# A change to a kernel

A Trainium2 kernel in Tile for eight cores. Each change is traced through the code before it is run; then its result is given, and at the end why.

## The inputs

From the reference program:

~~~python
D_MODEL = 1024
BATCH = 1
SEQ = 256
DEPTH = 1
HGRN_HEADS = 8
HGRN_DK = D_MODEL // HGRN_HEADS
HGRN_DV = D_MODEL // HGRN_HEADS
HGRN_CHUNK = 64
MOBA_HEADS = 8
MOBA_HD = D_MODEL // MOBA_HEADS
MOBA_BLOCK = 256
MOBA_TOPK = 3
MOBA_QCHUNK = 16
ROPE_THETA = 10000.0
D_FF = ((8 * D_MODEL + 3 * 256 - 1) // (3 * 256)) * 256
N_PROJ = 2 * HGRN_HEADS * HGRN_DK + 2 * HGRN_HEADS * HGRN_DV + 3 * MOBA_HEADS * MOBA_HD + 2 * D_MODEL
DN_ALPHA = (2.0 * DEPTH) ** 0.25
DN_BETA = (8.0 * DEPTH) ** -0.25
LN_EPS = 1e-5
RMS_EPS = 1e-6
kernel_name = 'hybrid_hgrn2_moba_deepnorm'
_drawn_inputs = setup_float32
def setup_float32(seed: int = 0) -> dict:
    key = jax.random.key(0)
    ks = jax.random.split(key, 16)
    def nrm(k, shape, scale):
        return jax.random.normal(k, shape, jnp.float32) * scale
    d_a = HGRN_HEADS * HGRN_DV
    d_b = MOBA_HEADS * MOBA_HD
    return {
        'x': nrm(ks[0], (BATCH, SEQ, D_MODEL), 1.0),
        'w_in': nrm(ks[1], (DEPTH, D_MODEL, N_PROJ), D_MODEL ** -0.5),
        'lb_logits': nrm(ks[2], (DEPTH + 1, HGRN_HEADS * HGRN_DK), 0.1),
        'hgrn_norm_w': 1.0 + nrm(ks[3], (DEPTH, d_a), 0.02),
        'w_branch_a': nrm(ks[4], (DEPTH, d_a, D_MODEL), d_a ** -0.5),
        'w_branch_b': nrm(ks[5], (DEPTH, d_b, D_MODEL), d_b ** -0.5),
        'b_gate': nrm(ks[6], (DEPTH, 2 * D_MODEL), 0.1),
        'w_out': nrm(ks[7], (DEPTH, D_MODEL, D_MODEL), D_MODEL ** -0.5 * DN_BETA),
        'ln1_w': 1.0 + nrm(ks[8], (DEPTH, D_MODEL), 0.02),
        'ln1_b': nrm(ks[9], (DEPTH, D_MODEL), 0.02),
        'w_ffn_in': nrm(ks[10], (DEPTH, D_MODEL, 2 * D_FF), D_MODEL ** -0.5),
        'w_ffn_down': nrm(ks[11], (DEPTH, D_FF, D_MODEL), D_FF ** -0.5 * DN_BETA),
        'ln2_w': 1.0 + nrm(ks[12], (DEPTH, D_MODEL), 0.02),
        'ln2_b': nrm(ks[13], (DEPTH, D_MODEL), 0.02),
    }
def setup_float32(seed=0):
    import zlib
    import numpy as np
    out = dict(_drawn_inputs(seed))
    spreads = {}
    factors = {'lb_logits': 8.0,
     'hgrn_norm_w': 24.97,
     'b_gate': 7.994,
     'ln1_w': 2.88,
     'ln1_b': 2.726,
     'ln2_w': 24.012,
     'ln2_b': 22.881,
     'w_branch_b': 3.19}
    for name, (base, spread) in spreads.items():
        noise = np.random.default_rng([zlib.crc32(name.encode()), seed]).standard_normal(out[name].shape)
        drawn = base * np.exp(spread * noise) if base else spread * noise
        out[name] = jnp.asarray(drawn.astype(out[name].dtype))
    for name, factor in factors.items():
        out[name] = (out[name] * factor).astype(out[name].dtype)
    return out
def setup_inputs():
    return {k: jnp.asarray(v).astype(jnp.bfloat16) for k, v in setup_float32(0).items()}
~~~

## The kernel

This version passes the check below.

~~~python
import numpy as np
import ml_dtypes
import concourse.bass as bass
import concourse.tile as tile
from concourse import mybir
BF = mybir.dt.bfloat16
F32 = mybir.dt.float32
A = mybir.AluOpType
AF = mybir.ActivationFunctionType
AX8 = ("core_a", "core_b", "hbm")
GROUP = [list(range(8))]
D = 1024
S = 256
NK = 8
FF = 2816
FC = FF // 8
ALPHA = 2.0 ** 0.25
LN_EPS = 1e-5
RMS_EPS = 1e-6
SCALE = 128 ** -0.5
LB_MIN = 5e-5
def input_shard_spec():
    return {
        "lb_logits": (None, AX8),
        "hgrn_norm_w": (None, AX8),
        "w_branch_a": (None, None, AX8),
        "w_branch_b": (None, None, AX8),
        "w_out": (None, None, AX8),
        "w_ffn_down": (None, AX8, None),
    }
def _rope_tables():
    half = 64
    inv = 10000.0 ** (-np.arange(half, dtype=np.float64) / half)
    ang = np.arange(S, dtype=np.float64)[None, :] * inv[:, None]
    c, s = np.cos(ang), np.sin(ang)
    t = np.concatenate([np.concatenate([c, c], 0), np.concatenate([-s, s], 0)], 1) * 128 ** -0.25
    return t.astype(ml_dtypes.bfloat16)
def _block_ones():
    i = np.arange(128) // 8
    return (i[:, None] == i[None, :]).astype(np.float32) / 1024
def kernel(tc: tile.TileContext, ins: dict, outs: list) -> None:
    nc = tc.nc
    V, SC, P, T, SY = nc.vector, nc.scalar, nc.gpsimd, nc.tensor, nc.sync
    out = outs[0]
    rope_d = nc.inline_tensor(_rope_tables(), name="rope_tab")
    bo_d = nc.inline_tensor(_block_ones(), name="blk_ones")
    with tc.sbuf_pool(name="sb", bufs=1) as sb, tc.psum_pool(name="ps", bufs=7) as pp, \
            tc.psum_pool(name="wp", bufs=1) as wpool:
        def tl(shape, dt, name):
            return sb.tile(shape, dt, name=name)
        def ps(name, dt=F32):
            n = 512 if dt == F32 else 1024
            return pp.tile([128, n], dt, name=name, tag="ps")
        xn = tl([128, 2, D], BF, "xn")
        xsrc = ins["x"][0].rearrange("(a p) d -> p a d", p=128)
        vrow = tl([32, 128], BF, "vrow")
        lrow = tl([2, 128], BF, "lrow")
        wz = tl([128, 512], BF, "wz")
        V.memset(vrow[:], 0.0)
        V.memset(wz[:], 0.0)
        SY.dma_start(out=lrow[:], in_=ins["lb_logits"][:, :])
        for a in range(2):
            SC.dma_start(out=xn[:, a, :], in_=xsrc[:, a, :])
        pid = SY.partition_id()
        wr = ins["w_in"][0].rearrange("(k p) n -> p k n", p=128)
        G_HQ, G_HF, G_HI, G_HG, G_MQ, G_MK, G_MV, G_GA, G_GB = range(9)
        wt = {}
        def load_group(g):
            t = tl([128, NK, 128], BF, f"w{g}")
            SY.dma_start(out=t[:], in_=wr[:, :, bass.ds(pid * 128 + g * 1024, 128)])
            wt[g] = t
        load_group(G_HF)
        load_group(G_HQ)
        rope = tl([128, 2, S], BF, "rope")
        load_group(G_MK)
        SY.dma_start(out=rope[:], in_=rope_d[:, :].rearrange("p (c t) -> p c t", c=2))
        load_group(G_MQ)
        SY.dma_start(out=vrow[0:8, :], in_=ins["ln1_w"][0].rearrange("(r c) -> r c", c=128))
        SY.dma_start(out=vrow[8:16, :], in_=ins["ln1_b"][0].rearrange("(r c) -> r c", c=128))
        SY.dma_start(out=vrow[16:17, :], in_=ins["hgrn_norm_w"][:, :])
        SY.dma_start(out=vrow[17:19, :],
                     in_=ins["b_gate"][0].rearrange("(g n) -> g n", g=2)[:, bass.ds(pid * 128, 128)])
        SY.dma_start(out=vrow[21:22, :], in_=ins["ln1_w"][:, bass.ds(pid * 128, 128)])
        load_group(G_HI)
        load_group(G_HG)
        load_group(G_MV)
        load_group(G_GA)
        load_group(G_GB)
        wb = {}
        def load_w(nm):
            t = tl([128, NK, 128], BF, nm + "_t")
            SY.dma_start(out=t[:], in_=ins[nm][0].rearrange("(p k) n -> p k n", k=NK))
            wb[nm] = t
        load_w("w_branch_b")
        load_w("w_branch_a")
        xown = tl([128, 2, 128], BF, "xown")
        SY.dma_start(out=xown[:], in_=xsrc[:, :, bass.ds(pid * 128, 128)])
        load_w("w_out")
        wfi = tl([128, NK, 2, FC], BF, "wfi")
        wfd = tl([128, 3, D], BF, "wfd")
        bo = tl([128, 128], F32, "bo")
        lnv = tl([128, 4, 128], BF, "lnv")
        wfsrc = ins["w_ffn_in"][0].rearrange("(k p) n -> p k n", p=128)
        def load_wfi(k, n, gate=True):
            if gate:
                SC.activation(wfi[0:1, k:k + n, 0, 0:1], wz[0:1, 0:n].unsqueeze(2), AF.Copy)
            for i in range(k, k + n):
                SY.dma_start(out=wfi[:, i], in_=wfsrc[:, i, :].rearrange("p (j f) -> p j f", j=2)
                             [:, :, bass.ds(pid * FC, FC)])
        load_wfi(0, 2, False)
        def load_wfd():
            V.memset(wfd[0:1, 0, 0:1], 0.0)
            SY.dma_start(out=wfd[:, 0:2, :], in_=ins["w_ffn_down"][0, 0:256].rearrange("(k p) n -> p k n", p=128))
            V.memset(wfd[0:1, 2, 0:1], 0.0)
            SY.dma_start(out=wfd[0:96, 2, :], in_=ins["w_ffn_down"][0, 256:352])
        def load_tail():
            V.memset(bo[0:1, 0:1], 0.0)
            SY.dma_start(out=bo[:], in_=bo_d[:, :])
            for i, nm in enumerate(("ln1_w", "ln1_b", "ln2_w", "ln2_b")):
                v = ins[nm][0].rearrange("(j c) -> j c", c=128)
                V.memset(lnv[0:1, i, 0:1], 0.0)
                SY.dma_start(out=lnv[:, i, :], in_=v.unsqueeze(0).broadcast_to([16, 8, 128]))
        ident = tl([128, 128], BF, "ident")
        P.memset(ident[:], 1.0)
        P.affine_select(out=ident[:], in_=ident[:], compare_op=A.is_equal, fill=0.0, base=0,
                        pattern=[[-1, 128]], channel_multiplier=1)
        mneg = tl([128, 128], BF, "mneg")
        P.memset(mneg[:], 0.0)
        P.affine_select(out=mneg[:], in_=mneg[:], compare_op=A.is_ge, fill=-30000.0, base=0,
                        pattern=[[-1, 128]], channel_multiplier=1)
        m01 = tl([128, 128], BF, "m01")
        P.memset(m01[:], 1.0)
        P.affine_select(out=m01[:], in_=m01[:], compare_op=A.is_ge, fill=0.0, base=0,
                        pattern=[[1, 128]], channel_multiplier=-1)
        zrow = wz[0:1, 0:128]
        cst = tl([128, 8], F32, "cst")
        P.memset(cst[:, 0:1], 0.0)
        P.memset(cst[:, 1:2], LN_EPS)
        P.memset(cst[:, 2:3], -0.5)
        P.memset(cst[:, 3:4], RMS_EPS)
        P.memset(cst[:, 4:5], 40.0)
        H = range(2)
        yaA = [tl([128, NK, 128], BF, f"yaA{h}") for h in H]
        ybA = [tl([128, NK, 128], BF, f"ybA{h}") for h in H]
        gA = [tl([128, NK, 128], BF, f"gA{h}") for h in H]
        rA = [tl([128, NK, 128], BF, f"rA{h}") for h in H]
        stA = [tl([128, NK, 2], F32, f"stA{h}") for h in H]
        rO = [tl([128, 128], BF, f"rO{h}") for h in H]
        pA = [tl([128, NK, 128], BF, f"pA{h}") for h in H]
        oA = [tl([128, D], BF, f"oA{h}") for h in H]
        shared = [t[:] for l in (yaA, ybA, gA, rA, stA, rO, pA, oA) for t in l]
        with tc.collective(replica_groups=GROUP, shared_outs=shared, sems=17) as cc:
            sems = list(cc.sems)
            def bcast(i, dst, src, **kw):
                inc = cc.remote_dma_broadcast_einops(dst, src, remote_sem=sems[i], **kw)
                cc.wait_inc(sems[i], inc, acquire=[dst])
            ET = mybir.EngineType
            man = tc.manual_schedule(engines={ET.PE, ET.Activation, ET.DVE, ET.Pool})
            man.__enter__()
            SC.preload_act_table_set("natural_log_exp_and_others")
            wps = wpool.tile([128, 512], F32, name="wps")
            def warm(n):
                for _ in range(n):
                    T.matmul(wps[:, 0:512], wz[:, 0:128], wz[:], start=True, stop=True)
            warm(6)
            xT = tl([128, NK, S], BF, "xT")
            for a in range(2):
                for q in range(2):
                    pt = ps(f"xt{a}{q}", BF)
                    for i in range(4):
                        k = 4 * q + i
                        T.transpose(pt[:, 128 * i:128 * (i + 1)], xn[:, a, 128 * k:128 * (k + 1)], ident[:])
                    dst = xT[:, 4 * q:4 * q + 4, 128 * a:128 * (a + 1)]
                    src = pt[:, 0:512].rearrange("p (k t) -> p k t", k=4)
                    if q == 0:
                        V.tensor_copy(dst, src)
                    else:
                        SC.activation(dst, src, AF.Copy)
            def projT(g, name):
                p = ps(name)
                for k in range(NK):
                    T.matmul(p[:, 0:S], wt[g][:, k, :], xT[:, k, :], start=(k == 0), stop=(k == NK - 1))
                return p
            def projN(g, name):
                p = ps(name)
                for h in H:
                    for k in range(NK):
                        T.matmul(p[:, 128 * h:128 * (h + 1)], xT[:, k, 128 * h:128 * (h + 1)], wt[g][:, k, :],
                                 start=(k == 0), stop=(k == NK - 1))
                return p
            pl = ps("pl", BF)
            T.transpose(pl[:, 0:2], lrow[:], ident[0:2, 0:2])
            lcol = tl([128, 2], F32, "lcol")
            V.tensor_copy(lcol[:], pl[:, 0:2])
            lt = tl([128, 8], F32, "lt")
            LD, LE, LP, LB, LBF, L1M = [slice(i, i + 1) for i in range(6)]
            V.tensor_tensor(lt[:, LD], lcol[:, 1:2], lcol[:, 0:1], A.subtract)
            V.tensor_scalar(lt[:, LD], lt[:, LD], 40.0, -40.0, A.min, A.max)
            SC.activation(lt[:, LE], lt[:, LD], AF.Exp)
            SC.activation(lt[:, LP], lt[:, LE], AF.Ln, bias=1.0)
            SC.activation(lt[:, LB], lt[:, LP], AF.Exp, scale=-1.0)
            p_hf = projT(G_HF, "p_hf")
            zc = tl([128, S], F32, "zc")
            V.tensor_scalar(zc[:], p_hf[:, 0:S], -40.0, None, A.max)
            V.tensor_scalar(lt[:, LBF], lt[:, LB], LB_MIN, None, A.max)
            V.tensor_tensor(lt[:, L1M], lt[:, LD], lt[:, LP], A.subtract)
            Ez = tl([128, S], F32, "Ez")
            SC.activation(Ez[:], zc[:], AF.Exp, scale=-1.0)
            l2 = tl([128, S], F32, "l2")
            SC.activation(l2[:], Ez[:], AF.Ln, scale=lt[:, LBF], bias=1.0)
            l1 = tl([128, S], F32, "l1")
            SC.activation(l1[:], Ez[:], AF.Ln, bias=1.0)
            warm(2)
            p_hq = projT(G_HQ, "p_hq")
            warm(2)
            qc = tl([128, S], F32, "qc")
            V.tensor_scalar(qc[:], p_hq[:, 0:S], -40.0, None, A.max)
            G = tl([128, S], F32, "G")
            V.tensor_tensor_scan(G[:], l2[:], l1[:], 0.0, A.add, A.subtract)
            w1 = tl([128, S], F32, "w1")
            P.tensor_tensor(w1[:], zc[:], l1[:], A.add)
            Eq = tl([128, S], F32, "Eq")
            SC.activation(Eq[:], qc[:], AF.Exp, scale=-1.0)
            Gv = G[:].rearrange("p (b s) -> p b s", s=16)
            aC = tl([128, S], F32, "aC")
            aCv = aC[:].rearrange("p (b s) -> p b s", s=16)
            V.tensor_tensor(aCv, Gv, Gv[:, :, 7:8].broadcast_to([128, 16, 16]), A.subtract)
            lq = tl([128, S], F32, "lq")
            SC.activation(lq[:], Eq[:], AF.Ln, bias=1.0)
            sg = tl([128, S], F32, "sg")
            SC.activation(sg[:], lq[:], AF.Exp, scale=-1.0)
            Mc = Gv[:, :, 7]
            ca = tl([128, 56], F32, "ca")
            M2 = Mc.rearrange("p (m u) -> p m u", u=2)
            M4 = Mc.rearrange("p (m u) -> p m u", u=4)
            M8 = Mc.rearrange("p (m u) -> p m u", u=8)
            c4 = lambda o: ca[:, o:o + 8].rearrange("p (m u) -> p m u", u=2)
            c8 = lambda o: ca[:, o:o + 8].rearrange("p (m u) -> p m u", u=4)
            P.tensor_tensor(ca[:, 0:8], M2[:, :, 1], M2[:, :, 0], A.subtract)
            V.tensor_tensor(c4(8), M4[:, :, 1:2].broadcast_to([128, 4, 2]), M4[:, :, 0:2], A.subtract)
            V.tensor_tensor(c4(16), M4[:, :, 2:4], M4[:, :, 1:2].broadcast_to([128, 4, 2]), A.subtract)
            V.tensor_tensor(c8(24), M8[:, :, 3:4].broadcast_to([128, 2, 4]), M8[:, :, 0:4], A.subtract)
            P.tensor_tensor(c8(32), M8[:, :, 4:8], M8[:, :, 3:4].broadcast_to([128, 2, 4]), A.subtract)
            P.tensor_tensor(ca[:, 40:48], Mc[:, 7:8].broadcast_to([128, 8]), Mc[:, 0:8], A.subtract)
            P.tensor_tensor(ca[:, 48:56], Mc[:, 8:16], Mc[:, 7:8].broadcast_to([128, 8]), A.subtract)
            kg = tl([128, S], F32, "kg")
            V.tensor_tensor(kg[:], w1[:], aC[:], A.add)
            KC = tl([128, S], BF, "KC")
            SC.activation(KC[:], kg[:], AF.Exp, scale=-1.0, bias=lt[:, L1M])
            Qs = tl([128, S], F32, "Qs")
            V.tensor_tensor(Qs[:], qc[:], sg[:], A.mult)
            eq = tl([128, S], F32, "eq")
            SC.activation(eq[:], aC[:], AF.Exp)
            QC = tl([128, S], BF, "QC")
            V.tensor_tensor(QC[:], Qs[:], eq[:], A.mult)
            cf = tl([128, 56], F32, "cf")
            SC.activation(cf[:], ca[:], AF.Exp)
            t1s = {}
            def rope_proj(g, name):
                p = projT(g, "p_" + name)
                sw = tl([128, S], BF, name + "_s")
                SC.activation(sw[64:128, :], p[0:64, 0:S], AF.Copy)
                SC.activation(sw[0:64, :], p[64:128, 0:S], AF.Copy)
                t1 = tl([128, S], BF, name + "_1")
                P.tensor_tensor(t1[:], sw[:], rope[:, 1, :], A.mult)
                t1s[name] = t1
                return p, sw
            def rope_mul(p, sw, name):
                t0 = tl([128, S], BF, name + "_0")
                V.tensor_tensor(t0[:], p[:, 0:S], rope[:, 0, :], A.mult)
                return t0, t1s[name]
            def rope_add(t, name):
                t0, t1 = t
                r = tl([128, S], BF, name + "_r")
                V.tensor_tensor(r[:], t0[:], t1[:], A.add)
                return r
            pmk = rope_proj(G_MK, "mk")
            KB = tl([128, 8, 2, 16], BF, "KB")
            KC2 = KC[:].rearrange("p (m u s) -> p m u s", u=2, s=16)
            V.tensor_tensor(KB[:, :, 0, :], KC2[:, :, 0, :],
                            cf[:, 0:8].unsqueeze(2).broadcast_to([128, 8, 16]), A.mult)
            V.tensor_copy(KB[:, :, 1, :], KC2[:, :, 1, :])
            def lvl(src, b, first, off, name, eng=V):
                n = 128 // b
                u = b // 16
                t = tl([128, n, u, 16], BF, name)
                sv = src[:].rearrange("p (m w u s) -> p m w u s", w=2, u=u, s=16)
                eng.tensor_tensor(t[:], sv[:, :, 0 if first else 1],
                                  cf[:, off:off + n * u].rearrange("p (m u) -> p m u", u=u)
                                  .unsqueeze(3).broadcast_to([128, n, u, 16]), A.mult)
                return t[:].rearrange("p m u s -> p (m u s)")
            K32 = lvl(KC, 32, True, 8, "K32")
            Q32 = lvl(QC, 32, False, 16, "Q32")
            K64 = lvl(KC, 64, True, 24, "K64")
            Q64 = lvl(QC, 64, False, 32, "Q64")
            KBf = KB[:].rearrange("p m u s -> p m (u s)")
            warm(2)
            pmq = rope_proj(G_MQ, "mq")
            warm(2)
            K128 = lvl(KC, 128, True, 40, "K128", P)
            Q128 = lvl(QC, 128, False, 48, "Q128", P)
            p_hi = projN(G_HI, "p_hi")
            hv = tl([128, 2, 128], BF, "hv")
            SC.activation(hv[:].rearrange("p a b -> p (a b)"), p_hi[:, 0:S], AF.Copy)
            def hgrn_scores(h):
                a_ps = ps(f"a{h}")
                T.matmul(a_ps[:, 0:128], zrow, zrow, start=True, stop=False)
                for b in range(4):
                    m = 4 * h + b
                    t0 = 128 * h + 32 * b
                    T.matmul(a_ps[32 * b:32 * b + 16, 32 * b:32 * b + 16], KC[:, t0:t0 + 16], QC[:, t0:t0 + 16],
                             start=False, stop=False)
                    T.matmul(a_ps[32 * b:32 * b + 32, 32 * b + 16:32 * b + 32], KBf[:, m, :],
                             QC[:, t0 + 16:t0 + 32], start=False, stop=False)
                for b in range(2):
                    o = 32 * (2 * h + b)
                    T.matmul(a_ps[64 * b:64 * b + 32, 64 * b + 32:64 * b + 64], K32[:, o:o + 32], Q32[:, o:o + 32],
                             start=False, stop=False)
                T.matmul(a_ps[0:64, 64:128], K64[:, 64 * h:64 * h + 64], Q64[:, 64 * h:64 * h + 64],
                         start=False, stop=False)
                T.matmul(a_ps[:, 0:128], zrow, zrow, start=False, stop=True)
                return a_ps
            def hgrn_mask(h, a_ps):
                aT = tl([128, 128], BF, f"aT{h}")
                V.tensor_tensor(aT[:], a_ps[:, 0:128], m01[:], A.mult)
                return aT
            def hgrn_o(h, aT, aT2):
                o_ps = ps(f"o{h}")
                if h:
                    T.matmul(o_ps[:, 0:128], aT2[:], hv[:, 0, :], start=True, stop=False)
                T.matmul(o_ps[:, 0:128], aT[:], hv[:, h, :], start=(h == 0), stop=True)
                st = tl([128, 4], F32, f"rst{h}")
                sq = tl([128, 128], BF, f"rsq{h}")
                SC.activation(sq[:], o_ps[:, 0:128], AF.Square, scale=128 ** -0.5, accum_out=st[:, 0:1])
                SC.activation(st[:, 2:3], st[:, 0:1], AF.Ln, bias=cst[:, 3:4])
                SC.activation(st[:, 1:2], st[:, 2:3], AF.Exp, scale=-0.5)
                return o_ps, st
            def hgrn_y(h, o_ps, st):
                y = tl([128, 128], BF, f"ya{h}")
                V.scalar_tensor_tensor(y[:], o_ps[:, 0:128], st[:, 1:2], hgs[:, 128 * h:128 * (h + 1)],
                                       A.mult, A.mult)
                return y
            def hgrn_send(h, y):
                yt = ps(f"yt{h}", BF)
                T.transpose(yt[:, 0:128], y[:], ident[:])
                yT = tl([128, 128], BF, f"yaT{h}")
                V.tensor_scalar(yT[:], yt[:, 0:128], vcol[:, 16:17], None, A.mult)
                bcast(2 * h + 1, yaA[h][:], yT[:], repeat="R (a k) t -> S (R a) k t", sizes=dict(k=8))
            def att_scores(h):
                n = 128 * (h + 1)
                s_ps = ps(f"s{h}")
                T.matmul(s_ps[:, 0:n], qr[:, 128 * h:128 * (h + 1)], kr[:, 0:n], start=True, stop=False)
                T.matmul(s_ps[:, n - 128:n], ident[:], mneg[:], start=False, stop=True)
                return s_ps
            def att_exp(h, s_ps):
                n = 128 * (h + 1)
                sm = tl([128, 4], F32, f"sm{h}")
                V.reduce_max(sm[:, 0:1], s_ps[:, 0:n], axis=mybir.AxisListType.X, negate=True)
                pr = tl([128, n], BF, f"pr{h}")
                SC.activation(pr[:], s_ps[:, 0:n], AF.Exp, bias=sm[:, 0:1], accum_out=sm[:, 2:3])
                return pr, sm
            def att_norm(h, pr, sm):
                n = 128 * (h + 1)
                V.reciprocal(sm[:, 3:4], sm[:, 2:3])
                pn = tl([128, n], BF, f"pn{h}")
                V.tensor_scalar(pn[:], pr[:], sm[:, 3:4], None, A.mult)
                return pn
            def att_tr(h, pn):
                n = 128 * (h + 1)
                pt = ps(f"pt{h}", BF)
                for j in range(h + 1):
                    T.transpose(pt[:, 128 * j:128 * (j + 1)], pn[:, 128 * j:128 * (j + 1)], ident[:])
                pT = tl([128, n], BF, f"pT{h}")
                V.tensor_copy(pT[:], pt[:, 0:n])
                return pT
            def att_out(h, pT):
                y_ps = ps(f"yb{h}")
                for j in range(h + 1):
                    T.matmul(y_ps[:, 0:128], mv[:, j, :], pT[:, 128 * j:128 * (j + 1)],
                             start=(j == 0), stop=(j == h))
                yT = tl([128, 128], BF, f"ybT{h}")
                SC.activation(yT[:], y_ps[:, 0:128], AF.Copy)
                bcast(2 * h, ybA[h][:], yT[:], repeat="R (a k) t -> S (R a) k t", sizes=dict(k=8))
            a0 = hgrn_scores(0)
            a1 = hgrn_scores(1)
            a2 = ps("a2")
            T.matmul(a2[:, 0:128], K128, Q128, start=True, stop=True)
            k0 = rope_mul(*pmk, "mk")
            aT0 = hgrn_mask(0, a0)
            kr = rope_add(k0, "mk")
            o0 = hgrn_o(0, aT0, None)
            p_hg = projN(G_HG, "p_hg")
            hc = tl([128, S], F32, "hgc")
            SC.activation(hc[:], p_hg[:, 0:S], AF.Relu, bias=cst[:, 4:5])
            he = tl([128, S], F32, "hge")
            SC.activation(he[:], hc[:], AF.Exp, scale=-1.0, bias=cst[:, 4:5])
            hl = tl([128, S], F32, "hgl")
            SC.activation(hl[:], he[:], AF.Ln, bias=1.0)
            hg = tl([128, S], F32, "hgg")
            SC.activation(hg[:], hl[:], AF.Exp, scale=-1.0)
            aT1 = hgrn_mask(1, a1)
            aT2 = tl([128, 128], BF, "aT2")
            V.tensor_copy(aT2[:], a2[:, 0:128])
            o1 = hgrn_o(1, aT1, aT2)
            q0 = rope_mul(*pmq, "mq")
            qr = rope_add(q0, "mq")
            s0 = att_scores(0)
            s1 = att_scores(1)
            pv = ps("pv", BF)
            T.transpose(pv[:, 0:32], vrow[:], ident[0:32, 0:32])
            vcol = tl([128, 32], F32, "vcol")
            V.tensor_copy(vcol[:], pv[:, 0:32])
            vcb = tl([128, 32], BF, "vcb")
            P.tensor_copy(vcb[:], vcol[:])
            vh = tl([128, 8], F32, "vh")
            P.tensor_scalar(vh[:, 0:6], vcol[:, 16:22], 0.5, None, A.mult)
            NWH, BGH, W1H = vh[:, 0:1], (vh[:, 1:2], vh[:, 2:3]), vh[:, 5:6]
            p_mv = projN(G_MV, "p_mv")
            e0 = att_exp(0, s0)
            e1 = att_exp(1, s1)
            hgs = tl([128, S], F32, "hgs")
            V.scalar_tensor_tensor(hgs[:], p_hg[:, 0:S], 1.0, hg[:], A.mult, A.mult)
            y0 = hgrn_y(0, *o0)
            pn0 = att_norm(0, *e0)
            y1 = hgrn_y(1, *o1)
            pn1 = att_norm(1, *e1)
            mv = tl([128, 2, 128], BF, "mv")
            SC.activation(mv[:].rearrange("p a b -> p (a b)"), p_mv[:, 0:S], AF.Copy)
            hgrn_send(0, y0)
            pT0 = att_tr(0, pn0)
            hgrn_send(1, y1)
            pT1 = att_tr(1, pn1)
            warm(1)
            att_out(0, pT0)
            att_out(1, pT1)
            load_wfi(2, 3)
            SC.preload_act_table_set("silu_and_others")
            gs = []
            for j, g in enumerate((G_GA, G_GB)):
                p = projT(g, f"p_g{j}")
                s = tl([128, S], BF, f"gs{j}")
                SC.activation(s[:], p[:, 0:S], AF.Tanh, scale=0.5, bias=BGH[j])
                gs.append(s)
            def merge(h):
                ts = slice(128 * h, 128 * (h + 1))
                m = []
                for j, (w, y) in enumerate(((wb["w_branch_a"], yaA[h]), (wb["w_branch_b"], ybA[h]))):
                    z = ps(f"z{j}{h}")
                    for k in range(NK):
                        T.matmul(z[:, 0:128], w[:, k, :], y[:, k, :], start=(k == 0), stop=(k == NK - 1))
                    t = tl([128, 128], BF, f"m{j}{h}")
                    V.scalar_tensor_tensor(t[:], gs[j][:, ts], 1.0, z[:, 0:128], A.add, A.mult)
                    m.append(t)
                g = tl([128, 128], BF, f"g{h}")
                V.tensor_tensor(g[:], m[0][:], m[1][:], A.add)
                bcast(4 + h, gA[h][:], g[:], repeat="R (a k) t -> S (R a) k t", sizes=dict(k=8))
            xoa = tl([128, 2, 128], F32, "xoa")
            xoT = tl([128, S], F32, "xoT")
            def residual():
                SC.activation(xoa[:], xown[:], AF.Copy, scale=ALPHA)
                pxo = ps("pxo", BF)
                for a in range(2):
                    T.transpose(pxo[:, 128 * a:128 * (a + 1)], xown[:, a, :], ident[:])
                V.tensor_scalar(xoT[:], pxo[:, 0:S], vcol[:, 21:22], ALPHA, A.mult, A.mult)
            wo = wb["w_out"]
            psts = {}
            def mix_T(h):
                ts = slice(128 * h, 128 * (h + 1))
                rp = ps(f"rp{h}")
                for k in range(NK):
                    T.matmul(rp[:, 0:128], wo[:, k, :], gA[h][:, k, :], start=(k == 0), stop=(k == NK - 1))
                rT = tl([128, 128], BF, f"rT{h}")
                V.scalar_tensor_tensor(rT[:], rp[:, 0:128], W1H, xoT[:, ts], A.mult, A.add)
                bcast(6 + h, rA[h][:], rT[:], repeat="R p t -> S p R t")
            def mix_N(h):
                rn = ps(f"rn{h}")
                for k in range(NK):
                    T.matmul(rn[:, 0:128], gA[h][:, k, :], wo[:, k, :], start=(k == 0), stop=(k == NK - 1))
                st = tl([128, 2], F32, f"pst{h}")
                rN = tl([128, 128], BF, f"rN{h}")
                V.scalar_tensor_tensor(rN[:], rn[:, 0:128], 0.5, xoa[:, h, :], A.mult, A.add,
                                       accum_out=st[:, 0:1])
                sq = tl([128, 128], BF, f"rnsq{h}")
                SC.activation(sq[:], rN[:], AF.Square, accum_out=st[:, 1:2])
                bcast(8 + h, stA[h][:], st[:], repeat="R p f -> S p R f")
                bcast(10 + h, rO[h][:], rN[:], rearrange="R (S p) c -> S (p R) c")
            cd = tl([2, 2, FC], BF, "cd")
            pcd = [ps(f"pc{j}") for j in range(2)]
            def cd_part(k0, k1):
                for k in range(k0, k1):
                    for j in range(2):
                        T.matmul(pcd[j][0:2, 0:FC], vcb[:, k:k + 9:8], wfi[:, k, j, :],
                                 start=(k == 0), stop=(k == NK - 1))
            def ln_stats(m, ex2, o, act=False):
                V.scalar_tensor_tensor(o[:, 0:1], m, -1.0, m, A.mult, A.mult)
                V.scalar_tensor_tensor(o[:, 1:2], ex2, o[:, 0:1], cst[:, 1:2], A.add, A.max)
                if act:
                    SC.activation(o[:, 3:4], o[:, 1:2], AF.Ln)
                    SC.activation(o[:, 2:3], o[:, 3:4], AF.Exp, scale=-0.5)
                else:
                    P.tensor_tensor(o[:, 2:3], o[:, 1:2], cst[:, 2:3], A.pow)
            def ffn_stats(h):
                stt = tl([128, 2], F32, f"stt{h}")
                V.tensor_reduce(stt[:], stA[h][:].rearrange("p r f -> p f r"), axis=mybir.AxisListType.X, op=A.add)
                V.scalar_tensor_tensor(stt[:], stt[:], 1.0 / D, cst[:, 0:2], A.mult, A.add)
                o = tl([128, 8], F32, f"ln1{h}")
                ln_stats(stt[:, 0:1], stt[:, 1:2], o)
                ms = tl([128, 2], BF, f"ms{h}")
                V.tensor_scalar(ms[:, 0:1], stt[:, 0:1], -1.0, None, A.mult)
                return o, ms
            def ms0f(ms, o):
                V.tensor_tensor(ms[:, 1:2], o[:, 1:2], o[:, 2:3], A.mult)
            def ffn_mm(h, k0, k1, hp=None):
                hp = hp or [ps(f"h{j}{h}") for j in range(2)]
                for k in range(k0, k1):
                    for j in range(2):
                        T.matmul(hp[j][:, 0:FC], rA[h][:, k, :], wfi[:, k, j, :], start=(k == 0), stop=False)
                return hp
            def ffn_mt(h, ms):
                mp = ps(f"mp{h}", BF)
                T.transpose(mp[0:2, 0:128], ms[:], ident[:])
                mt = tl([2, 128], BF, f"mt{h}")
                V.tensor_copy(mt[:], mp[0:2, 0:128])
                return mt
            def ffn_corr(hp, mt):
                for j in range(2):
                    T.matmul(hp[j][:, 0:FC], mt[:], cd[:, j, :], start=False, stop=True)
            def ffn_silu(h, hp, o):
                s = tl([128, FC], BF, f"fs{h}")
                SC.activation(s[:], hp[0][:, 0:FC], AF.Silu, scale=o[:, 2:3])
                return s
            def ffn_mul(h, hp, o, s):
                act = tl([128, FC], BF, f"act{h}")
                V.scalar_tensor_tensor(act[:], hp[1][:, 0:FC], o[:, 2:3], s[:], A.mult, A.mult)
                return act
            def ffn_act(h, hp, o):
                return ffn_mul(h, hp, o, ffn_silu(h, hp, o))
            def ffn_tr(h, act, dve=False):
                at = ps(f"at{h}", BF)
                T.transpose(at[:, 0:128], act[:, 0:128], ident[:])
                T.transpose(at[:, 128:256], act[:, 128:256], ident[:])
                T.transpose(at[0:96, 256:384], act[:, 256:352], ident[:])
                aT = tl([128, 3, 128], BF, f"actT{h}")
                V.tensor_copy(aT[:, 0:2, :], at[:, 0:256].rearrange("p (f t) -> p f t", f=2))
                if dve:
                    V.tensor_copy(aT[0:96, 2, :], at[0:96, 256:384])
                else:
                    SC.activation(aT[0:96, 2, :], at[0:96, 256:384], AF.Copy)
                return aT
            def ffn_down(h, aT, n):
                dp = ps(f"dp{n}{h}")
                for f in range(3):
                    kk = 128 if f < 2 else 96
                    T.matmul(dp[:, 0:512], aT[0:kk, f, :], wfd[0:kk, f, :].rearrange("p (j n c) -> p n j c", n=2, c=128)[:, n],
                             start=(f == 0), stop=(f == 2))
                return dp
            parts = [tl([128, 2, 512], BF, f"part{h}") for h in H]
            def part_copy(h, n, dp):
                part = parts[h]
                if h == 0:
                    dst = part[:].rearrange("p a b -> p (a b)").rearrange("p (j n c) -> p n j c", n=2, c=128)[:, n]
                    src = dp[:, 0:512].rearrange("p (j c) -> p j c", c=128)
                if h == 0 and n == 0:
                    V.tensor_copy(dst, src)
                elif h == 0:
                    SC.activation(dst, src, AF.Copy)
                else:
                    V.tensor_copy(part[:, n, 0:224], dp[:, 0:224])
                    SC.activation(part[:, n, 224:512], dp[:, 224:512], AF.Copy)
                if h == 0 and n:
                    bcast(12, pA[0][:], part[:].rearrange("p a b -> p (a b)"), rearrange="R (S p) (j c) -> S (p j) R c",
                          sizes=dict(j=8))
                elif h:
                    bcast(13 + 3 * n, pA[1][n::2], part[:, n, :], rearrange="R (S p) (j c) -> S (p j) R c",
                          sizes=dict(j=4))
            def own_a(h):
                st = tl([128, 2], F32, f"ost{h}")
                cp = tl([128, 128], BF, f"ocp{h}")
                V.tensor_scalar(cp[:], rO[h][:], 1.0, 0.0, A.mult, A.add, accum_out=st[:, 0:1])
                SC.activation(cp[:], rO[h][:], AF.Square, accum_out=st[:, 1:2])
                return st
            def own_b(h, st):
                bp = ps(f"bp{h}")
                T.matmul(bp[:, 0:2], bo[:], st[:], start=True, stop=True)
                o = tl([128, 8], F32, f"oln{h}")
                V.tensor_tensor(o[:, 4:6], bp[:, 0:2], cst[:, 0:2], A.add)
                ln_stats(o[:, 4:5], o[:, 5:6], o)
                t = tl([128, 128], F32, f"x1n{h}")
                V.scalar_tensor_tensor(t[:], rO[h][:], o[:, 4:5], lnv[:, 0, :], A.subtract, A.mult)
                return t, o
            def own_c(h, t, o):
                V.scalar_tensor_tensor(t[:], t[:], o[:, 2:3], lnv[:, 1, :], A.mult, A.add)
                return t
            def final_sum(h, x1):
                yp = ps(f"yp{h}")
                for r in range(NK):
                    T.matmul(yp[:, 0:128], ident[:], pA[h][:, r, :], start=(r == 0), stop=(r == NK - 1))
                z = tl([128, 128], F32, f"z2{h}")
                st = tl([128, 2], F32, f"fst{h}")
                V.scalar_tensor_tensor(z[:], x1[:], ALPHA, yp[:, 0:128], A.mult, A.add, accum_out=st[:, 0:1])
                sq = tl([128, 128], BF, f"fsq{h}")
                SC.activation(sq[:], z[:], AF.Square, accum_out=st[:, 1:2])
                return z, st
            def final_ln(h, z, st):
                bp = ps(f"bp2{h}")
                T.matmul(bp[:, 0:2], bo[:], st[:], start=True, stop=True)
                o = tl([128, 8], F32, f"fln{h}")
                V.tensor_scalar(o[:, 0:1], bp[:, 0:1], bp[:, 0:1], -1.0, A.mult, A.mult)
                V.scalar_tensor_tensor(o[:, 1:2], bp[:, 1:2], o[:, 0:1], cst[:, 0:1], A.add, A.max)
                SC.activation(o[:, 3:4], o[:, 1:2], AF.Ln, bias=cst[:, 1:2])
                SC.activation(o[:, 2:3], o[:, 3:4], AF.Exp, scale=-0.5)
                t = tl([128, 128], F32, f"fo{h}")
                V.scalar_tensor_tensor(t[:], z[:], bp[:, 0:1], lnv[:, 2, :], A.subtract, A.mult)
                ob = tl([128, 128], BF, f"fob{h}")
                V.scalar_tensor_tensor(ob[:], t[:], o[:, 2:3], lnv[:, 3, :], A.mult, A.add)
                bcast(14 + h, oA[h][:], ob[:], repeat="R (p j) c -> S (R p) (j c)", sizes=dict(j=8))
                SY.dma_start(out=out[0, 128 * h:128 * (h + 1), :], in_=oA[h][:])
            merge(0)
            load_wfi(5, 2)
            residual()
            merge(1)
            load_wfi(7, 1)
            cd_part(0, 3)
            mix_T(0)
            mix_N(0)
            cd_part(3, 5)
            mix_T(1)
            mix_N(1)
            load_wfd()
            load_tail()
            cd_part(5, 6)
            o0, ms0 = ffn_stats(0)
            hp0 = ffn_mm(0, 0, 6)
            ms0f(ms0, o0)
            mt0 = ffn_mt(0, ms0)
            ffn_mm(0, 6, 8, hp0)
            cd_part(6, 8)
            SC.activation(cd[:, 0, :], pcd[0][0:2, 0:FC], AF.Copy)
            V.tensor_copy(cd[:, 1, :], pcd[1][0:2, 0:FC])
            x0a = own_a(0)
            o1, ms1 = ffn_stats(1)
            x1a = own_a(1)
            hp1 = ffn_mm(1, 0, 2)
            ffn_corr(hp0, mt0)
            s0 = ffn_silu(0, hp0, o0)
            ms0f(ms1, o1)
            ffn_mm(1, 2, 3, hp1)
            mt1 = ffn_mt(1, ms1)
            act0 = ffn_mul(0, hp0, o0, s0)
            x0b = own_b(0, x0a)
            ffn_mm(1, 3, 4, hp1)
            x1b = own_b(1, x1a)
            ffn_mm(1, 4, 6, hp1)
            aT0 = ffn_tr(0, act0)
            x1_0 = own_c(0, *x0b)
            x1_1 = own_c(1, *x1b)
            ffn_mm(1, 6, 8, hp1)
            ffn_corr(hp1, mt1)
            s1 = ffn_silu(1, hp1, o1)
            SC.preload_act_table_set("natural_log_exp_and_others")
            dn0 = ffn_down(0, aT0, 0)
            act1 = ffn_mul(1, hp1, o1, s1)
            warm(1)
            aT1 = ffn_tr(1, act1, True)
            dn0b = ffn_down(0, aT0, 1)
            part_copy(0, 0, dn0)
            part_copy(0, 1, dn0b)
            dn1 = ffn_down(1, aT1, 0)
            part_copy(1, 0, dn1)
            dn1b = ffn_down(1, aT1, 1)
            part_copy(1, 1, dn1b)
            z0 = final_sum(0, x1_0)
            final_ln(0, *z0)
            z1 = final_sum(1, x1_1)
            final_ln(1, *z1)
            man.__exit__(None, None, None)
~~~

## The check

Each version is built for the chip and then run in the instruction-level simulator with its race detector on. The run must end, and the outputs must be finite and agree with the reference within bounds. A version can fail by a data race, a semaphore race, a deadlock, NaN or inf, wrong values, a read of memory that it has not written, or a refusal by the build. The simulator fills memory that was never written with NaN and refuses most reads of bytes that still belong to an earlier tile. Tile gives a tile its slot at its first write; tiles of one tag take their slots in the order in which the code first writes them, while other ready work may be reordered; a deadlock over slots is found when the kernel is built. The race detector takes semaphore waits and drains, with what follows from them, as order. Queue order serves between TensorE's matmuls and transposes, except in the row-tile case below; on another engine it does not order a compute instruction's write after an earlier compute instruction's read, whatever the distance. It also counts as data races, when nothing orders them, two engines on one PSUM bank and 32-partition quadrant, reads included; two matmuls from different row tiles of one tiling mode into one bank and quadrant; and two Pool instructions in which different Q7 cores both read or both write the same 16 partitions, the cores being counted from each operand's start partition. A wait on an engine's compute instruction covers its earlier compute instructions. Most reads of SBUF or PSUM bytes last written under another tensor's name are refused, padding included.

## Change 1, to the kernel above

~~~diff
--- before.py
+++ after.py
@@ -3,6 +3,8 @@
 import concourse.bass as bass
 import concourse.tile as tile
 from concourse import mybir
+from concourse.libnrt import logical_to_physical_core_id, PhysicalAddress
+from concourse.replica_groups import get_hbm_peer
 BF = mybir.dt.bfloat16
 F32 = mybir.dt.float32
 A = mybir.AluOpType
@@ -148,8 +150,9 @@
         rO = [tl([128, 128], BF, f"rO{h}") for h in H]
         pA = [tl([128, NK, 128], BF, f"pA{h}") for h in H]
         oA = [tl([128, D], BF, f"oA{h}") for h in H]
-        shared = [t[:] for l in (yaA, ybA, gA, rA, stA, rO, pA, oA) for t in l]
-        with tc.collective(replica_groups=GROUP, shared_outs=shared, sems=17) as cc:
+        GX = tl([128, 2, 256], BF, 'GX')
+        shared = [GX[:]] + [t[:] for l in (yaA, ybA, gA, rA, stA, rO, pA, oA) for t in l]
+        with tc.collective(replica_groups=GROUP, shared_outs=shared, sems=18) as cc:
             sems = list(cc.sems)
             def bcast(i, dst, src, **kw):
                 inc = cc.remote_dma_broadcast_einops(dst, src, remote_sem=sems[i], **kw)
@@ -441,6 +444,15 @@
                 s = tl([128, S], BF, f"gs{j}")
                 SC.activation(s[:], p[:, 0:S], AF.Tanh, scale=0.5, bias=BGH[j])
                 gs.append(s)
+            n0 = 0
+            for arm in tc.SwitchCoreId([ET.Pool], n=128):
+                me = arm.logical % 8
+                peer = get_hbm_peer(arm.pa)
+                cc.remote_dma(GX[:, me % 2, :], gs[0][:], remote_sem=sems[17], pid=peer.peer_pid, routing_id=peer.peer_routing_id, dma_engine_mask=0xffff)
+                cc.remote_dma(GX[:, 1 - me % 2, :], gs[0][:], remote_sem=sems[17], pid=arm.pa.pnc, routing_id=arm.pa.rid, dma_engine_mask=0xffff)
+            cc.wait_inc(sems[17], 32, acquire=[GX[:]])
+            gj = tl([128, 512], BF, "gj")
+            V.tensor_copy(gj[:], GX[:].rearrange("p a b -> p (a b)"))
             def merge(h):
                 ts = slice(128 * h, 128 * (h + 1))
                 m = []
~~~

### Trace

1. Hunks in order.
- Imports: `logical_to_physical_core_id`, `PhysicalAddress` and `get_hbm_peer`. Only the last is used.
- New tile `GX` [128, 2, 256] BF, 1024 bytes per partition, placed first in `shared`; `sems=17` becomes 18, so index 17 is new.
- After the tanh gates: a `tc.SwitchCoreId([ET.Pool], n=128)` whose arms each send `gs[0]` twice by `cc.remote_dma`. Then come `cc.wait_inc(sems[17], 32, acquire=[GX[:]])`, a new tile `gj` [128, 512] BF and a VectorE copy of all of `GX` into `gj`. `n0 = 0` is unused.

2. Space. `GX` and `gj` add 1024 bytes per partition each, 2 KiB in all. No PSUM tile or pool tag is added, so the `ps` rotation of seven banks is unchanged. Growth is small.

3. Semaphore indices. `bcast` uses 2h and 2h+1 (0 to 3), 4+h, 6+h, 8+h, 10+h, 12, 13+3n (13 and 16), and 14+h (14, 15). The old highest is 16, so 17 belongs to the new exchange alone. `sems` has 18 entries, and index 17 exists.

4. Semaphore value. Does 32 mean that both transfers landed? Each core receives one send from its peer and one from itself. The Trainium skill's DMA page states that a DMA counts its engines on the semaphore, and that only the full 16 says all its data has landed. With `dma_engine_mask=0xffff`, two sends give 16 + 16 = 32. The same page warns about two DMAs sharing one semaphore: an intermediate value says nothing about either one. Here the wait is for the whole total, and no third DMA feeds `sems[17]`, so 32 is reached only when both are complete. The wait is neither short nor too large. How `remote_dma` reports its increment is not printed; the count agrees with 16 per send.

5. Source operand. `gs[0]` is [128, 256] BF, written whole by `SC.activation(s[:], p[:, 0:S], AF.Tanh, ...)` before the switch. Each destination slice `GX[:, x, :]` is [128, 256] BF, so shapes and dtype agree. `gs[0]` is only read afterwards, in `merge`, so no overwrite of the source follows.

6. Which slot of `GX` does each send address? The two lines are `cc.remote_dma(GX[:, me % 2, :], ..., pid=peer.peer_pid, ...)` and `cc.remote_dma(GX[:, 1 - me % 2, :], ..., pid=arm.pa.pnc, ...)`. The answer depends on the parity of the peer. The architecture page of the Trainium skill gives NC0+NC1, NC2+NC3 and so on as the pairs sharing one HBM stack. The kernel's axis tuple `AX8 = ("core_a", "core_b", "hbm")` also has `hbm` innermost. With adjacent numbering, the peer of `me` is `me` with its low bit flipped.

7. By hand for pair 0 and 1.
- Core 0: peer send goes to `GX[:, 0]` on core 1; self send goes to `GX[:, 1]` on core 0.
- Core 1: peer send goes to `GX[:, 1]` on core 0; self send goes to `GX[:, 0]` on core 1.
- Arrivals on core 0: slot 1 from itself and slot 1 from core 1. Slot 0 receives nothing.
- Arrivals on core 1: slot 0 from itself and slot 0 from core 0. Slot 1 receives nothing.

8. A middle pair and the last. Pair 2 and 3: core 2 receives twice into slot 1, core 3 twice into slot 0. Pair 6 and 7: core 6 receives twice into slot 1, core 7 twice into slot 0. The collision happens on every core. The two formulas would separate the slots only if both peers had the same parity of `arm.logical`. The mapping from logical to physical ids is not printed, so this remains the one opening.

9. Does anything order the two writes into one slot? One is issued by the Pool queue of core p, the other by the Pool queue of its peer. The only wait, `cc.wait_inc(sems[17], 32, ...)`, stands after both sends and orders the reader after them, not one write after the other. The DMA page says that even two DMAs through the same engine are not ordered, and these come from two cores. They write the same 512 bytes on each of 128 partitions with different data (each core has its own `gs[0]`). That is a write-write data race on `GX`.

10. The reader. `V.tensor_copy(gj[:], GX[:].rearrange("p a b -> p (a b)"))` takes all 512 columns. The half with index `me % 2` has no writer: no memset of `GX` appears, and neither send reaches it. So that half is also a read of unwritten memory, later in time, because the copy stands after the wait that needs both racing writes.

11. Remaining places. `gj` is read nowhere, so no output depends on the exchange and wrong values cannot arise from it. Deadlock: each core sends before it waits, and the peer does likewise, so no cycle of waits appears between the pair. `n=128` covers logical ids beyond eight, and `me = arm.logical % 8` folds them without changing parity.

12. Weighing. With adjacent HBM peers, two faults are certain on all cores: the unordered pair of writes into one half of `GX`, and the copy of the other, unwritten half. The writes come before the copy, so the data race is expected to be met first, with the unwritten read as the alternative report. A pass would need same-parity peers, which the pairing of neighbouring cores makes unlikely.

Verdict before the run: it fails with a data race (chance of passing: 17 in 100).

### Result

The version failed with a data race.

~~~text
concourse.bass_interp.WorkerRaceCondition: Worker process crashed during simulation: 5 (exit code 1), 6 (exit code 1), 7 (exit code 1), 8 (exit code 1)
Worker 5 raised bass_rust.RaceCondition: Multi-core race on GX_186: prior op issued by core 4, current op issued by core 5 (detected on core 4)
WRITE(GX_186) without proper synchronization with prior op WRITE(GX_186) that updates collective_17_88 to 16, but this WRITE only waited on collective_17_88 >= 0.
Prior Instruction I-572 :  PL RemoteDMAHostgenTriggerAnt out=[dt.bfloat16@GX_186_set+256:[[512, 128], [1, 256]]] in=[dt.bfloat16@gs0_553_set:[[256, 128], [1, 256]]] local_sem_update=SyncUpdate(sync_type='semaphore', id=133, ant_name='DMAHOSTGEN2_88', update_mode='sem-add-imm', update_value=16, update_reg=None) dma_engine_masks=[65535] alu_ops=[0] n_srcs=[1] n_dsts=[1] dst_core_ids=[2] dst_routing_ids=[0] dst_write_sems=[118] dst_write_sem_names=['collective_17_88'] src_core_ids=[256] src_read_sems=[256] src_read_sem_names=['']  layer=timed_kernel
Current Instruction I-573 :  PL RemoteDMAHostgenTriggerAnt wait:S[monotonic_255]>=R[Pool_monotonic_255_cnt] out=[dt.bfloat16@GX_186_set+256:[[512, 128], [1, 256]]] in=[dt.bfloat16@gs0_553_set:[[256, 128], [1, 256]]] local_sem_update=SyncUpdate(sync_type='semaphore', id=132, ant_name='DMAHOSTGEN1_88', update_mode='sem-add-imm', update_value=16, update_reg=None) dma_engine_masks=[65535] alu_ops=[0] n_srcs=[1] n_dsts=[1] dst_core_ids=[2] dst_routing_ids=[0] dst_write_sems=[118] dst_write_sem_names=['collective_17_88'] src_core_ids=[256] src_read_sems=[256] src_read_sem_names=['']  layer=timed_ker [cut]
Prior Instruction Traceback:
File "kernel.py", line 452, in kernel
cc.remote_dma(GX[:, 1 - me % 2, :], gs[0][:], remote_sem=sems[17], pid=arm.pa.pnc, routing_id=arm.pa.rid, dma_engine_mask=0xffff)
~~~

## Why change 1 failed

Another version passed the same check. Against the failing version:

~~~diff
--- before.py
+++ after.py
@@ -449,7 +449,7 @@
                 me = arm.logical % 8
                 peer = get_hbm_peer(arm.pa)
                 cc.remote_dma(GX[:, me % 2, :], gs[0][:], remote_sem=sems[17], pid=peer.peer_pid, routing_id=peer.peer_routing_id, dma_engine_mask=0xffff)
-                cc.remote_dma(GX[:, 1 - me % 2, :], gs[0][:], remote_sem=sems[17], pid=arm.pa.pnc, routing_id=arm.pa.rid, dma_engine_mask=0xffff)
+                cc.remote_dma(GX[:, me % 2, :], gs[0][:], remote_sem=sems[17], pid=arm.pa.pnc, routing_id=arm.pa.rid, dma_engine_mask=0xffff)
             cc.wait_inc(sems[17], 32, acquire=[GX[:]])
             gj = tl([128, 512], BF, "gj")
             V.tensor_copy(gj[:], GX[:].rearrange("p a b -> p (a b)"))
~~~

The cause is the slot choice. The peer send writes `GX[:, me % 2, :]` on the other core, while the self send writes `GX[:, 1 - me % 2, :]` on its own.

On core 4, `me % 2` is 0, so its self send (I-572) goes to slot 1, element offset 256. Core 5 has `me % 2` = 1, and its peer send (I-573) goes to slot 1 on core 4. Both instructions print `GX_186_set+256:[[512, 128], [1, 256]]`.

Each send adds 16 to `collective_17_88`. The message says the second write "only waited on collective_17_88 >= 0", so nothing orders it after the first. `cc.wait_inc(sems[17], 32, acquire=[GX[:]])` merely announces the count: the later copy of `GX` waits for 32, neither send does. The deciding rule, from the message, is that two writes of the same bytes from two cores need a wait between them.

The repair puts the self send in `GX[:, me % 2, :]`. On core 4 the self send then fills slot 0 and core 5 fills slot 1. The destinations are disjoint, which cures the race.

The Trainium skill's DMA page also leaves such writes unordered, so the contested half of `GX` could hold either core's data. However, `GX` goes only into `gj`, which nothing reads, and the count still reaches 32.

On a chip no output would change, so only the checker objects here.

The trace in hindsight. The forecast was right. Steps 6 to 9 decided it: opposite parity of the two peers sends both writes into one half of `GX`. 

The result settles the opening left in steps 6 and 8, where the mapping was not printed and neighbour pairing was inferred: cores 4 and 5 are peers of opposite parity, since both wrote at +256. It also confirms 16 per send, which step 4 took from the DMA page and checked against the total of 32.

The second fault, step 10's unwritten half, was not run, as the race stopped the simulation. The passing version lacks it: its self and peer sends fill both halves.

To carry over. When cores exchange data with a peer and also send to themselves, write out, for one receiving core, the slot each incoming send names, using the sender's own index. Each slot should get exactly one writer, because a shared total awaited by the reader orders no write after another.
